# Transformer layer: gated mixer, layer norms, 64-expert mixture plus shared expert

A Trainium2 kernel in Tile, and a series of changes to it. Each change is traced through the code, then its result is given.

The kernel runs a token mixer and first layer norm over 1024 tokens, routes each token to eight of 64 experts, and sums the routed and shared expert outputs in the DRAM tile `acc` before a final layer norm. Expert weights are loaded in three pieces into `raw` tiles (the very first routed piece into `ya` tiles), split into `hi` and `lo` tiles, and used by `Routed`, `Rest` and `Wide` units, whose results `scatter_add` accumulates into `acc`. `Shared` units store `ALPHA` times h plus the shared output for tiles 0 and 1, and `held` covers tiles 4 to 7. Tiles 2 and 3 get `ALPHA` times h from `preset`, and `SharedLast` adds the shared output to their `sums` at the end. Tracked dependencies, slot counts per tag and a manual order on the PE for the routed units order the work.

## The inputs

The reference program's inputs, by name, type and shape:

~~~text
x: float32 [1, 1024, 1024]
w_in: float32 [1, 1024, 2560]
hg_lb_logits: float32 [2, 512]
hg_norm_g: float32 [1, 512]
w_pool: float32 [1, 4, 128, 128]
pool_scale: float32 [1, 512]
w_out: float32 [1, 1024, 1024]
ln1_g: float32 [1, 1024]
ln1_b: float32 [1, 1024]
w_router: float32 [1, 1024, 64]
router_bias: float32 [1, 64]
w_gate: float32 [1, 64, 1024, 256]
w_up: float32 [1, 64, 1024, 256]
w_down: float32 [1, 64, 256, 1024]
ws_gate: float32 [1, 1024, 256]
ws_up: float32 [1, 1024, 256]
ws_down: float32 [1, 256, 1024]
ln2_g: float32 [1, 1024]
ln2_b: float32 [1, 1024]
~~~

## The kernel

This version passes the check below. Parts that the changes do not touch are left out, as marked.

~~~python
import itertools
import math
from contextlib import ExitStack
import concourse.bass as bass
import concourse.tile as tile
from concourse import mybir
from concourse._compat import with_exitstack
F32 = mybir.dt.float32
F32R = mybir.dt.float32r
BF16 = mybir.dt.bfloat16
I32 = mybir.dt.int32
U8 = mybir.dt.uint8
AF = mybir.ActivationFunctionType
ALU = mybir.AluOpType
P = 128
SEQ = 1024
D = 1024
NK = D // P
HEADS = 4
HALF = 512
NC4 = HALF // P
ALPHA = 2.0 ** 0.25
LN_EPS = 1e-5
RMS_EPS = 1e-6
EXPERTS = 64
FF = 256
SLOTS = 1152
DUMMY = 256
BIG = 3.0e38
CAPS = ((2, 192), (4, 176), (4, 160), (4, 152), (4, 148), (8, 144), (8, 136), (30, 128))
CAP = [cap for n, cap in CAPS for _ in range(n)]
SHARED_BY = (2, 2, 2, 4, 4, 4, 8, 8)
REST = [(c, m, P // n) for c, n in enumerate(SHARED_BY) for m in range(n)]
N_REST = len(REST)
WIDE = 152
MAX_BLOCKS = -(-(SEQ - CAP[-1]) // P)
LAST = 4
ROUTE_AT = 2
OUT0_AT = 5
ORDER = ("0 1 2 3 u3 u2 u1 u0", "0 1 u0 u1 2 3 u3 u2")
OUT_ORDER = [0, 1, 2, 4, 5, 6, 7, 3]
POP = (1, 2, 8)
XBANKS = (("lv", "pj", "mi", "pj"), ("lv", "pj"))
AT_END = (2, 3)
SLOTS_HI, SLOTS_LO, SLOTS_RAW = (5, 0), (4, 1), (3, 6)
AHEAD = 4
CALM = 6
BEHIND = 3
IN_RANGE = "ids, counts and blocks are worked out on the chip within these bounds for any scores"
@with_exitstack
def tile_layer(ctx: ExitStack, tc: tile.TileContext, x, w_in, hg_lb_logits, hg_norm_g, w_pool, pool_scale, w_out,
               ln1_g, ln1_b, w_router, router_bias, w_gate, w_up, w_down, ws_gate, ws_up, ws_down, ln2_g, ln2_b, out):
    nc = tc.nc
    PSUM = bass.MemoryType.PSUM
    SP = mybir.EngineType.SP
    x, w_in, w_out, w_pool, out = x[0], w_in[0], w_out[0], w_pool[0], out[0]
    w_router, w_gate, w_up, w_down = w_router[0], w_gate[0], w_up[0], w_down[0]
    const = ctx.enter_context(tc.tile_pool(name="const", bufs=1))
    psum = ctx.enter_context(tc.tile_pool(name="psum", bufs=1, space=PSUM))
    def bank(tag, shape=(P, 512)):
        return psum.tile([P, 512], F32, tag=tag, name=tag, bufs={"pj": 4, "lv": 2, "mi": 2}[tag])
    def split(hi, lo, src, eng=None):
        last_split[0] = nc.scalar.activation(hi, src, AF.Copy)
        (eng or nc.vector).tensor_sub(lo, src, hi.bitcast(F32))
    last_mm = [None]
    last_split = [None]
    def mm3(ps, sh, sl, mh, ml, first, last):
        nc.tensor.matmul(ps, sh, mh, start=first, stop=False)
        nc.tensor.matmul(ps, sh, ml, start=False, stop=False)
        last_mm[0] = nc.tensor.matmul(ps, sl, mh, start=False, stop=last)
    def rsqrt(pool, src, n):
        y = pool.tile([P, n], F32, tag=f"rs_y{n}", name="rs_y", bufs=2)
        t = pool.tile([P, n], F32, tag=f"rs_t{n}", name="rs_t", bufs=2)
# ... lines 74 to 80 left out
    ident = const.tile([P, P], F32, name="ident")
    ones = const.tile([P, P], F32, name="ones")
    nc.vector.memset(ones, 1.0)
    mhalf = const.tile([P, 1], F32, name="mhalf")
    nc.vector.memset(mhalf, -0.5)
    par = const.tile([P, 32], F32, name="par")
    LB, OML, GN, PSC = 0, 4, 8, 12
    rc = ctx.enter_context(tc.tile_pool(name="rc", bufs=1))
    dram = ctx.enter_context(tc.tile_pool(name="dram", bufs=1, space=bass.MemoryType.DRAM))
    tk = ctx.enter_context(tc.tile_pool(name="tk", bufs=1))
    left = ctx.enter_context(ExitStack())
    rt = ctx.enter_context(tc.tile_pool(name="rt", bufs=1, side="right"))
    right = ctx.enter_context(ExitStack())
    b1 = right.enter_context(tc.tile_pool(name="b1", bufs=1, side="right"))
    a1 = left.enter_context(tc.tile_pool(name="a1", bufs=1))
    def t2(tag, bufs, dt=F32, shape=(P, HALF)):
        return a1.tile(list(shape), dt, tag=tag, name=tag, bufs=bufs)
    def rows_tile():
        return tk.tile([P, D], F32, tag="h", name="h", bufs=4)
    def x_parts(k, n):
        t = tk.tile([P, 2 * NK * WIDE], F32R, tag="xt", name="xt", bufs=2)
# ... lines 102 to 109 left out
    jp = b1.tile([P, HALF], I32, tag="mxh", name="jp", bufs=8)[:, :P]
# ... lines 111 to 117 left out
    masks = [a1.tile([P, P], U8, tag=f"mask{i}", name=f"mask{i}", bufs=1) for i in range(5)]
    inv_cnt = a1.tile([P, 16], F32, name="inv_cnt")
# ... lines 120 to 134 left out
    def setup_params():
        ps = bank("mi")
        nc.tensor.transpose(ps[:, :16], stage[0:16, :P], ident[0:16, 0:16])
        raw = const.tile([P, 16], F32, name="rawpar")
        nc.vector.tensor_copy(raw, ps[:, :16])
        mx = const.tile([P, 4], F32, name="mxpar")
        ex = const.tile([P, 8], F32, name="expar")
# ... lines 142 to 151 left out
    wph = a1.tile([P, 4, P], F32R, name="wph")
    wpl = a1.tile([P, 4, P], F32R, name="wpl")
    def load_piece(src, shape, eng=None):
        raw = b1.tile([P, 512], F32, tag="wraw", name="wraw", bufs=3)
        hi = b1.tile([P, 512], F32R, tag="whi", name="whi", bufs=4)
        lo = b1.tile([P, 512], F32R, tag="wlo", name="wlo", bufs=4)
# ... lines 158 to 163 left out
    def out_src(n, k):
        return w_out[k * P:(k + 1) * P, n * 512:(n + 1) * 512].rearrange("(k p) c -> p k c", p=P), (1, 512)
    def order(text):
        return [step for w in text.split() for step in ([("u", int(w[1]))] if w[0] == "u" else [(k, int(w)) for k in "fqvg"])]
    kinds = [order(text) for text in ORDER]
    GROUPS = [[((0, 1, 2, 3), (0,)), ((0, 1, 2, 3), (1,))], [((0, 1), (0, 1)), ((2, 3), (0, 1))]]
    BATCHES = [[(0, 1), (2, 3)], [(0, 1), (2, 3)]]
# ... lines 171 to 189 left out
    carry_u = [a1.tile([P, 16], F32, tag=f"cu{g}", name=f"cu{g}") for g in range(4)]
    S = {}
    def x_transposed(hf, xts):
        xh = [a1.tile([P, 4, HALF], F32R, tag="xh", name="xh", bufs=2) for _ in range(2)]
        xl = [a1.tile([P, 4, HALF], F32R, tag="xl", name="xl", bufs=2) for _ in range(2)]
        xts = xts or [load_x(hf * NC4 + t) for t in range(NC4)]
        n = 0
        for kh, t in [(kh, t) for t in range(NC4) for kh in range(2)] if hf == 0 else [(kh, t) for kh in range(2) for t in range(NC4)]:
            ps = bank(XBANKS[hf][n % len(XBANKS[hf])]).rearrange("p (a b) -> p a b", a=4)
            for k in range(4):
                nc.tensor.transpose(ps[:, k, :], xts[t][:, (kh * 4 + k) * P:(kh * 4 + k + 1) * P], ident)
            c = slice(t * P, (t + 1) * P)
            split(xh[kh][:, :, c], xl[kh][:, :, c], ps)
            n += 1
        return xh, xl
# ... lines 205 to 215 left out
    def blocks(t, lv):
        return t.rearrange("p (n s l) -> p n s l", s=2, l=lv)
    def chunks(t):
        return t.rearrange("p (c t) -> p c t", t=P)
# ... lines 220 to 227 left out
    def make_silu(tag, bufs, ps):
        sg = t2("sg", 1)
        nc.scalar.activation(sg, ps, AF.Sigmoid)
        q = t2(tag, bufs) if tag != "q" else a1.tile([P, NC4, P + P // 2], F32, tag="qq", name="qq", bufs=2)
# ... lines 232 to 286 left out
    def state(hf, h, r):
# ... lines 288 to 296 left out
        s_new = a1.tile([P, NC4, P], F32, tag="S", name="S", bufs=2)
# ... lines 298 to 306 left out
        if hf == 0:
            S[h] = a1.tile([P, P], F32, name=f"S{h}")
            nc.gpsimd.tensor_copy(S[h], prev)
        return r["qp"], states
    def mixed(slot, src_fn):
        m = t2("mix", 1)
        src_fn(m)
        hi = b1.tile([P, HALF], F32R, tag="mxh", name="mxh", bufs=8)
        lo = b1.tile([P, HALF], F32R, tag="mxl", name="mxl", bufs=8)
# ... lines 316 to 363 left out
    lng, lnb = [rt.tile([P, D], F32, tag="yc", name=name, bufs=2) for name in ("lng", "lnb")]
    def row_bcast(dst, src, eng=nc.gpsimd):
        eng.dma_start(dst, bass.AP(tensor=src.tensor, offset=src.offset, ap=[[0, P], [1, src.shape[-1]]]))
    def layer_norm(pool, ts, g, b, hf):
        n = len(ts)
        mv = pool.tile([P, n, 2], F32, tag=f"mv{n}", name="mv", bufs=2)
        var = pool.tile([P, n], F32, tag=f"var{n}", name="var", bufs=2)
        for i, t in enumerate(ts):
            st = pool.tile([P, 2, 6], F32, tag="st", name="st", bufs=2)
# ... lines 373 to 376 left out
        if hf:
            rstd = pool.tile([P, n], F32, tag="rstd", name="rstd", bufs=2)
# ... lines 379 to 389 left out
    def out_project(hf, mx, groups):
        hts = {}
        after = []
        for tiles, cols in groups:
# ... lines 394 to 412 left out
            if cols[-1] == 1:
                batches = [b for b in BATCHES[hf] if b[0] in tiles]
                for batch in batches:
                    pair = [hts[t] for t in batch]
                    layer_norm(rt, pair, lng, lnb, hf)
                    for t in batch:
                        nc.scalar.dma_start(h_ext[(hf * NC4 + t) * P:(hf * NC4 + t + 1) * P, :], hts[t])
                    go = lambda t0=hf * NC4 + batch[0], pair=pair: route(t0, pair)
                    if hf and tiles != groups[-1][0]:
                        after.append(go)
                    else:
                        chosen = go()
        return hf * NC4 + batches[-1][0], chosen
    def route(t0, pair):
        while waiting:
            with tc.issue_after(normed[0].ins):
                send(*waiting.pop())
        chosen = choose(t0, pair)
        if t0 + len(pair) < SEQ // P:
            waiting.append((t0, chosen, slots_of(t0, chosen)))
            if t0 < NC4:
                send(*waiting.pop())
        with tc.issue_after(scored[0].ins):
            preset(t0, pair)
        if t0 == NC4:
            shared_weights()
        return chosen
    h_ext = dram.tile([SEQ + DUMMY, D], F32, name="h_ext")
    acc = dram.tile([SEQ + DUMMY, D], F32, name="acc")
    table = dram.tile([EXPERTS * SLOTS, 2], F32, name="table")
    def setup_dram(z):
        for i in range(DUMMY // P):
            nc.gpsimd.dma_start(h_ext[SEQ + i * P:SEQ + (i + 1) * P, :], z)
            nc.gpsimd.dma_start(acc[SEQ + i * P:SEQ + (i + 1) * P, :], z)
        pad = t2("k", 2).rearrange("p (s o) -> p s o", o=2)[:EXPERTS]
        nc.gpsimd.memset(pad, 0)
        nc.gpsimd.iota(pad[:, :, 0], pattern=[[1, DUMMY]], base=SEQ, channel_multiplier=0, allow_small_or_imprecise_dtypes=True)
        tv = table.rearrange("(e s) o -> e s o", s=SLOTS)
        for c in range(0, SLOTS, DUMMY):
            n = min(DUMMY, SLOTS - c)
            nc.gpsimd.dma_start(tv[:, c:c + n, :], pad[:, :n, :])
    wr = rt.tile([P, NK * P], F32R, tag="xc", name="wr", bufs=2).rearrange("p (k e) -> p k e", k=NK)
    passing = rt.tile([P, NK * P], F32, tag="xc", name="passing", bufs=2)
    places = dict(zip(("lt", "s", "sel", "m8", "gt", "eq", "wscr"), (0, 256, 384, 512, 640, 768, 896, 1024)))
    bias_b = rt.tile([P, EXPERTS], F32, name="bias_b")
    lower = rt.tile([P, 8, 8], F32, name="lower")
    stacked = rt.tile([P, EXPERTS], F32, name="stacked")
    ebase = rt.tile([P, EXPERTS], F32, name="ebase")
    tri = rt.tile([P, P], BF16, name="tri")
    onesb = rc.tile([P, P], BF16, name="onesb")
    pairs = rt.tile([P, SEQ // P, 8, 2], F32, name="pairs")
    slots = rt.tile([P, SEQ // P, 8], I32, name="slots")
    eighth = rc.tile([P, 8], F32, name="eighth")
    sum_c = rc.tile([P, 2], F32, name="sum_c")
    tmp_c = rc.tile([P, 2, 8], F32, name="tmp_c")
    m_sum = rc.tile([P, EXPERTS], BF16, name="m_sum")
    iota_e = rc.tile([P, EXPERTS], F32, name="iota_e")
    wr_raw = b1.tile([P, HALF], F32, tag="mxl", name="wr_raw", bufs=8).rearrange("p (k e) -> p k e", k=NK)
# ... lines 471 to 486 left out
    def rtile(tag, shape, dt=F32):
# ... lines 488 to 490 left out
        return rt.tile([P, 2] + shape, dt, tag=tag, name=tag, bufs=1)
    def choose(t0, hts):
        T = len(hts)
# ... lines 494 to 496 left out
        else:
            both = [wp.tile([P, 2048], F32R, tag=t, name=t, bufs=n[0]).rearrange("p (c a b) -> p c a b", c=2, b=2 * P)
# ... lines 499 to 552 left out
    def slots_of(t0, chosen):
        hts, mb, mk, s = chosen
        T = len(hts)
        pp = bank("mi")[:, :T * EXPERTS].rearrange("p (t e) -> p t e", t=T)
        for t in range(T):
            nc.tensor.matmul(pp[:, t, :], tri, mb[:, t, :], start=True, stop=False)
            if t:
                nc.tensor.matmul(pp[:, t, :], onesb, mb[:, 0, :], start=False, stop=False)
            nc.tensor.matmul(pp[:, t, :], onesb, m_sum, start=False, stop=True)
        wt = rtile("wt", [EXPERTS])
        nc.vector.tensor_mul(wt, mk, s)
        ws = rtile("ws", [])
        nc.vector.tensor_reduce(ws, wt, axis=mybir.AxisListType.X, op=ALU.add)
        nc.vector.reciprocal(ws, ws)
        for t in range(T):
            nc.vector.tensor_scalar(wt[:, t, :], wt[:, t, :], ws[:, t:t + 1], 2.5, op0=ALU.mult, op1=ALU.mult)
        code = rtile("code", [EXPERTS])
        nc.vector.tensor_add(code, pp, ebase[:, None, :].to_broadcast([P, T, EXPERTS]))
        nc.vector.tensor_mul(code, code, mk)
        c8 = rtile("c8", [8])
        for t in range(T):
            nc.vector.max(c8[:, t, :], code[:, t, :])
        if t0 + T < SEQ // P:
            for t in range(T):
                nc.vector.tensor_add(m_sum, m_sum, mb[:, t, :])
        return code, c8, wt
    def send(t0, chosen, placed):
        hts = chosen[0]
        code, c8, wt = placed
        T = len(hts)
        pair = pairs[:, t0:t0 + T]
        scr = rtile("wscr", [EXPERTS])
        ci = slots[:, t0:t0 + T]
        placed_at[0] = nc.vector.tensor_scalar(ci, c8, -1.0, None, op0=ALU.add)
        for t in range(T):
            for j in range(8):
                nc.vector.scalar_tensor_tensor(scr[:, t, :], code[:, t, :], c8[:, t, j:j + 1], wt[:, t, :], op0=ALU.is_equal, op1=ALU.mult,
                                               accum_out=pair[:, t, j, 1:2])
        for t in range(T):
            for j in range(8):
                sc = nc.gpsimd.indirect_dma_start(out=table[:, :], out_offset=bass.IndirectOffsetOnAxis(ap=ci[:, t, j:j + 1], axis=0),
                                                  in_=pair[:, t, j, :], in_offset=None)
                for o in scatters:
                    tc.declare_no_dep(sc.ins, o.ins, reason="each token of an expert has a slot of its own")
                scatters.append(sc)
    def preset(t0, hts):
        for t, ht in enumerate(hts):
            if t0 + t in AT_END:
                nc.scalar.activation(ht, ht, AF.Copy, scale=ALPHA)
                nc.scalar.dma_start(acc[(t0 + t) * P:(t0 + t + 1) * P, :], ht)
    ids_i = rc.tile([1, EXPERTS], I32, name="ids_i")
    nblk = rc.tile([1, EXPERTS], F32, name="nblk")
    nblk_i = rc.tile([1, EXPERTS + 1], I32, name="nblk_i")
    caps_i = rc.tile([1, EXPERTS], I32, name="caps_i")
    idx_a = rc.tile([P, EXPERTS], I32, name="idx_a")
    idx_c = rc.tile([P, len(SHARED_BY)], I32, name="idx_c")
    idx_s = rc.tile([64, N_REST], I32, name="idx_s")
    gate_a = rc.tile([P, EXPERTS], F32, name="gate_a")
    gate_s = rc.tile([64, N_REST], F32, name="gate_s")
    def rank_experts(mb):
        E = EXPERTS
        pc = bank("mi")
        parts = [m_sum] + [mb[:, t, :] for t in range(mb.shape[1])]
        for i, m in enumerate(parts):
            nc.tensor.matmul(pc[:, 0:E], onesb, m, start=i == 0, stop=m is parts[-1])
        for i, m in enumerate(parts):
            nc.tensor.matmul(pc[:E, E:E + 1], m, onesb[:, 0:1], start=i == 0, stop=m is parts[-1])
        cnt = rc.tile([P, 1], F32, name="cnt")
        nc.vector.tensor_copy(cnt[:E], pc[:E, E:E + 1])
        col = rc.tile([P, 2], F32, name="col")
        nc.gpsimd.iota(col[:, 0:1], pattern=[[0, 1]], base=0, channel_multiplier=1, allow_small_or_imprecise_dtypes=True)
        nc.vector.scalar_tensor_tensor(col[:E, 1:2], cnt[:E], float(E), col[:E, 0:1], op0=ALU.mult, op1=ALU.subtract)
        key = rc.tile([P, E], F32, name="key")
        nc.vector.scalar_tensor_tensor(key, pc[:, 0:E], float(E), iota_e, op0=ALU.mult, op1=ALU.subtract)
        rank = rc.tile([P, 1], F32, name="rank")
        nc.vector.tensor_scalar(key[:E], key[:E], col[:E, 1:2], None, op0=ALU.is_gt, op1=ALU.add, accum_out=rank[:E])
        perm = rc.tile([P, E], F32, name="perm")
# ... lines 630 to 634 left out
        loads = rc.tile([1, E], F32, name="loads")
        nc.vector.tensor_copy(loads, p2[0:1, E:2 * E])
        return perm, loads
    def count_blocks(loads):
        E = EXPERTS
        over = rc.tile([1, E], F32, name="over")
# ... lines 641 to 650 left out
        worst = rc.tile([1, 1], F32, name="worst")
        nc.vector.tensor_reduce(worst, nblk, axis=mybir.AxisListType.X, op=ALU.max)
        nc.vector.tensor_copy(nblk_i[:, E:], worst)
    def rank_tables(perm, tmp):
        E = EXPERTS
        lists = tmp[:, :384].rearrange("p (s o) -> p s o", o=2)
        nc.sync.dma_start(lists, table.rearrange("(e s) o -> e s o", s=SLOTS)[:, 0:192, :])
        p3 = bank("mi")
        nc.tensor.matmul(p3[:, 0:E], lists[:, 0:P, 0], perm[:E], start=True, stop=True)
        for i, n in enumerate((64, 32, 16)):
            same = tmp[:, 384 + i * P:512 + i * P]
            nc.gpsimd.tensor_copy(same.rearrange("p (m s) -> p m s", s=n), lists[:, None, P:P + n, 0].to_broadcast([E, P // n, n]))
            nc.tensor.matmul(p3[:, (1 + i) * E:(2 + i) * E], same, perm[:E], start=True, stop=True)
        for q in range(2):
            n = P if q == 0 else 64
            nc.tensor.matmul(p3[:n, (4 + q) * E:(5 + q) * E], lists[:, q * P:q * P + n, 1], perm[:E], start=True, stop=True)
        nc.vector.tensor_copy(idx_a, p3[:, 0:E])
        for i, n in enumerate((64, 32, 16)):
            cs = [c for c, by in enumerate(SHARED_BY) if by == P // n]
            r0 = (1 + i) * E + REST.index((cs[0], 0, n))
            pv = p3[:, r0:r0 + len(cs) * P // n].rearrange("p (c m) -> p c m", c=len(cs))
# ... lines 672 to 684 left out
    def slot(tag, n, shape, dt, early=False):
        if not early:
            turns[tag] = turns.get(tag, -1) + 1
        pool, bufs = (wp, n[0]) if early or turns[tag] % sum(n) >= n[1] else (cp, n[1])
        return pool.tile([P, shape], dt, tag=tag, name=tag, bufs=bufs)
    sent = []
    def load_piece_of(w, j, early=False, into=None, wide=False):
        raw = into or [slot("raw", SLOTS_RAW, 1024, F32, early) for _ in range(2)]
        for q in range(2):
            if j < 2:
                src = w[q].rearrange("(p k) f -> p (k f)", k=NK)[:, j * 1024:(j + 1) * 1024]
            else:
                src = w[2].rearrange("(j p) f -> j p f" if wide else "(p j) f -> j p f", j=2)[q]
            sent.append(nc.sync.dma_start(raw[q], src).ins)
            if not early and len(sent) <= 6 + 2 * CALM and len(sent) > 6 + BEHIND:
                tc.add_manual_dep(sent[-1], sent[-1 - BEHIND].name, mybir.DependencyInfo(mybir.DependencyClass.Sync, mybir.DependencyReason.DATA), reason="the lists of tokens come between")
        return raw
# ... lines 702 to 711 left out
                      raw[kh][q].rearrange("p (k f) -> p k f", k=4)[:, :, j * P:(j + 1) * P])
            yield parts
    def is_wide(r):
        return r is not None and P < CAP[r] <= WIDE
    w_shared = (ws_gate[0], ws_up[0], ws_down[0])
    xT = x_transposed(0, x_first)
    with tc.issue_after(last_split[0].ins):
        for i in range(3):
            prefetch()
    setup_masks()
    def setup_later(after):
        z = rows_tile()
        first = nc.gpsimd.memset(z, 0.0)
        tc.add_manual_dep(first.ins, after.name, mybir.DependencyInfo(mybir.DependencyClass.Sync, mybir.DependencyReason.DATA), reason="the loads that the start needs come first")
        with tc.issue_after(first.ins):
            setup_rest(z)
    def setup_rest(z):
# ... lines 729 to 785 left out
    wp = left.enter_context(tc.tile_pool(name="wp", bufs=1))
    shared = []
    def shared_weights():
        raws = [load_piece_of(w_shared, j, True) for j in range(3)]
        shared.extend(list(split_halves(raws[j], None, True))[-1] for j in range(3))
    t0, chosen = out_project(1, mx[1], GROUPS[1])
    right.close()
    cp = right.enter_context(tc.tile_pool(name="cp", bufs=1, side="right"))
# ... lines 794 to 797 left out
    lists = rt.tile([64, D], F32, tag="yc", name="yc", bufs=2)[:EXPERTS]
# ... lines 799 to 801 left out
    def extra_rows():
        return cp.tile([P, D], F32, tag="xg", name="xg", bufs=3)
# ... lines 804 to 814 left out
    def tokens_c(g, n):
        xc = [rt.tile([P, NK * P], F32R, tag="xc", name="xc", bufs=2) for _ in range(2)]
# ... lines 817 to 824 left out
    def d_w(pieces, j, n):
        return [t[:, j * D + n * 512:j * D + (n + 1) * 512] for t in pieces[2]]
    def swiglu(pg, pu, gate, n):
        sg = wp.tile([P, FF], F32, tag="sg", name="sg", bufs=2)
        nc.scalar.activation(sg[:n], pg, AF.Silu)
        h = wp.tile([P, FF], F32, tag="hh", name="hh", bufs=2)
# ... lines 831 to 841 left out
    def h_tile(tag):
        return wp.tile([P, 2 * P + 64], F32R, tag=tag, name=tag, bufs=2)
    def h_tiles():
        return [h_tile(t) for t in ("hTh", "hTl")]
    class UnitA:
# ... lines 847 to 849 left out
        def y_tile(self):
            return cp.tile([P, D], F32, tag="ya", name="ya", bufs=2)
        def gate_up(self, part):
            if part == 0:
                self.pg = bank("pj")
            for k in range(NK // 2 * part, NK // 2 * (part + 1)):
                wh, wl = gu_w(self.w, k)
                mm3(self.pg[:self.n], *self.x(k), wh, wl, k == 0, k == NK - 1)
            if part:
                self.h = swiglu(self.pg[:self.n, :FF], self.pg[:self.n, FF:], self.gate, self.n)
        def turn(self):
            n = self.n
            ph = h_transposed(self.h, n)
            hT = [t[:, :2 * n] for t in h_tiles()]
            split(*hT, ph)
            self.hT = [t.rearrange("p (j t) -> p j t", j=2) for t in hT]
        def down(self):
            y = self.y_tile()
            for n in range(2):
                ps = bank("pj")
                for j in range(2):
                    wh, wl = d_w(self.w, j, n)
                    mm3(ps[:self.n], self.hT[0][:, j, :], self.hT[1][:, j, :], wh, wl, j == 0, j == 1)
                self.take_y(y[:self.n, n * 512:(n + 1) * 512], ps[:self.n], n)
            self.store(y)
    class Shared(UnitA):
        gate = None
        def __init__(self, t, w):
            self.t, self.w = t, w
        def load(self):
            self.g = extra_rows()
            nc.sync.dma_start(self.g, h_ext[self.t * P:(self.t + 1) * P, :])
        def tokens(self):
            self.xT = tokens_a(self.g, self.n)
        def y_tile(self):
            return self.g
        def take_y(self, y, ps, n):
            nc.vector.scalar_tensor_tensor(y, self.g[:, n * 512:(n + 1) * 512], ALPHA, ps, op0=ALU.mult, op1=ALU.add)
        def store(self, y):
            nc.sync.dma_start(acc[self.t * P:(self.t + 1) * P, :], y)
    class SharedHeld(Shared):
        def load(self):
            self.g, self.held = h_parts[self.t]
        def tokens(self):
            pass
        def x(self, k):
            return self.held[k]
        def gate_up(self, part):
            with tc.issue_after(scored[0].ins):
                super().gate_up(part)
    class SharedLast(Shared):
        def y_tile(self):
            return sums[self.t]
        def take_y(self, y, ps, n):
            nc.vector.tensor_add(y, y, ps)
        def store(self, y):
            pass
    class Routed(UnitA):
        def __init__(self, r):
            self.r = r
            self.n = min(CAP[r], P)
        def load(self):
            self.g = rows_tile()
            gather(self.g[:self.n], idx_a[:self.n, self.r:self.r + 1])
        def tokens(self):
            self.xT = tokens_a(self.g, self.n)
            self.gate = gate_a[:self.n, self.r:self.r + 1]
        def take_y(self, y, ps, n):
            nc.scalar.activation(y, ps, AF.Copy)
        def store(self, y):
            self.sent = scatter_add(y[:self.n], idx_a[:self.n, self.r:self.r + 1])
    class Rest:
        def __init__(self, r, lead, routed):
            self.r, self.routed = r, routed
            self.c, self.m, self.n = REST[r]
            self.lead = lead if self.m else self
        def load(self):
            if self.m == 0:
                self.g = gather(extra_rows(), idx_c[:, self.c:self.c + 1])
        def tokens(self):
            if self.m == 0:
                self.xc = tokens_c(self.g, self.n)
            self.xT = self.lead.xc[self.m]
            self.gate = gate_s[:, self.r:self.r + 1]
        def gate_up(self, part):
            n = self.n
            if part == 0:
                self.pg = bank("pj")
            pg = self.pg
            for k in range(NK // 2 * part, NK // 2 * (part + 1)):
                wh, wl = gu_w(self.w, k)
                x = self.xT[:, k].rearrange("p s t -> p (s t)")
                nc.tensor.matmul(pg[:2 * n], x, wh, start=k == 0, stop=False)
                nc.tensor.matmul(pg[:2 * n], x, wl, start=False, stop=k == NK - 1)
            if part == 0:
                return
            f = rt.tile([64, D], F32, tag="yc", name="fold", bufs=2)[:, :2 * FF]
            nc.scalar.activation(f[:n], pg[n:2 * n], AF.Copy)
            nc.vector.tensor_add(f[:n], f[:n], pg[0:n])
            self.h = swiglu(f[:n, :FF], f[:n, FF:], self.gate, n)
        def turn(self):
            n = self.n
            ph = h_transposed(self.h, n).rearrange("p (j t) -> p j t", j=2)
            self.hT = h_tile("hTh")[:, :4 * n].rearrange("p (j s t) -> p j s t", j=2, s=2)
            split(self.hT[:, :, 0], self.hT[:, :, 1], ph)
        def down(self):
            n, cut = self.n, CAP[self.r] - P
            y = rt.tile([64, D], F32, tag="yc", name="yc", bufs=2)
            for half in range(2):
                ps = bank("pj")
                for j in range(2):
                    h = self.hT[:, j].rearrange("p s t -> p (s t)")
                    for i, w in enumerate(d_w(self.w, j, half)):
                        nc.tensor.matmul(ps[:2 * n], h, w, start=j + i == 0, stop=j + i == 2)
                yn = y[:n, half * 512:(half + 1) * 512]
                nc.scalar.activation(yn, ps[n:2 * n], AF.Copy)
                nc.vector.tensor_add(yn, yn, ps[0:n])
            s = scatter_add(y[:cut], idx_s[:cut, self.r:self.r + 1])
            tc.declare_no_dep(s.ins, self.routed.sent.ins, reason="one expert's tokens are distinct")
    class Wide:
        def __init__(self, r, lead):
            self.r = r
            self.c, self.m, self.span = REST[r]
            self.n = CAP[r]
            self.lead = lead if self.m else self
        def load(self):
            self.g = gather(rows_tile(), idx_a[:, self.r:self.r + 1])
            if self.m == 0:
                self.gx = gather(extra_rows(), idx_c[:, self.c:self.c + 1])
        def tokens(self):
            xt = x_parts(NK, self.n)
            transposed(self.g, P, lambda kh, ps: split(xt[:, kh * 4:kh * 4 + 4, 0, :P], xt[:, kh * 4:kh * 4 + 4, 1, :P], ps))
            if self.m == 0:
                self.xc = tokens_c(self.gx, self.span)
            nc.gpsimd.tensor_copy(xt[:, :, :, P:], self.lead.xc[self.m][:, :, :, :self.n - P])
            self.xt = xt
        def gate_up(self, part):
            n = self.n
            if part == 0:
                self.hT = h_tiles()
            ps = [bank("pj") for _ in range(2)]
            for k in range(NK):
                x = self.xt[:, k].rearrange("p s t -> p (s t)")
                for q in range(2):
                    wh, wl = [t.rearrange("p (q k f) -> p q k f", q=2, k=NK)[:, q, k] for t in self.w[part]]
                    products = [(wh, 2 * n), (wl, n)][::-1 if k == NK - 1 else 1]
                    for i, (w, cols) in enumerate(products):
                        nc.tensor.matmul(ps[q][:, :cols], w, x[:, :cols], start=k + i == 0, stop=k + i == NK)
            g, u = [wp.tile([P, FF], F32, tag=t, name=t, bufs=2)[:, :n] for t in ("sg", "hh")]
            for t, p in zip((g, u), ps):
                nc.scalar.activation(t, p[:, n:2 * n], AF.Copy)
                nc.vector.tensor_add(t, t, p[:, :n])
            nc.scalar.activation(g, g, AF.Silu)
            nc.vector.tensor_mul(u, u, g)
            hT = self.hT[part]
            nc.gpsimd.memset(hT[:, n:P + 32].bitcast(F32), 0.0)
            split(hT[:, :P], hT[:, P + 64:], u[:, :P])
            split(hT[:, P:n], hT[:, P + 32:n + 32], u[:, P:], nc.gpsimd)
        def turn(self):
            pass
        def down(self):
            r, n, cut = self.r, self.n, self.n - P
            y = cp.tile([P, D], F32, tag="ya", name="ya", bufs=2)
            rest = rt.tile([64, D], F32, tag="yc", name="yc", bufs=2)
            for half in range(2):
                ps = bank("pj")
                for j in range(2):
                    mm3(ps, self.hT[j][:, :P], self.hT[j][:, P + 64:], *d_w(self.w, j, half), j == 0, j == 1)
                nc.scalar.activation(y[:, half * 512:(half + 1) * 512], ps, AF.Copy, scale=gate_a[:, r:r + 1])
            sent = scatter_add(y, idx_a[:, r:r + 1])
            for half in range(2):
                ps = bank("pj")
                for j in range(2):
                    h = self.hT[j][:, P:n + 32]
                    for i, w in enumerate(d_w(self.w, j, half)):
                        nc.tensor.matmul(ps[:cut + 32], h, w, start=j + i == 0, stop=j + i == 2)
                yn = rest[:cut, half * 512:(half + 1) * 512]
                nc.scalar.activation(yn, ps[32:32 + cut], AF.Copy)
                nc.vector.tensor_add(yn, yn, ps[:cut])
            nc.gpsimd.tensor_scalar(rest[:cut], rest[:cut], gate_s[:cut, r:r + 1], None, op0=ALU.mult)
            s = scatter_add(rest[:cut], idx_s[:cut, r:r + 1])
            tc.declare_no_dep(s.ins, sent.ins, reason="one expert's tokens are distinct")
    def scatter_add(y, idx):
        return nc.gpsimd.indirect_dma_start(out=acc[:, :], out_offset=bass.IndirectOffsetOnAxis(ap=idx, axis=0),
                                            in_=y, in_offset=None, compute_op=ALU.add)
    singles = list(range(N_REST, EXPERTS))
    order_r = []
    for r in range(N_REST):
        order_r.append(r)
        while len(singles) > LAST and (len(singles) - LAST) * N_REST > (EXPERTS - N_REST - LAST) * (N_REST - 1 - r):
            order_r.append(singles.pop(0))
    order_r += singles
    def routed_weights(r):
        e = nc.values_load(ids_i[0:1, r:r + 1], engines=[SP], min_val=0, max_val=EXPERTS - 1, skip_runtime_bounds_check_because=IN_RANGE)
        return [w[bass.ds(e, 1)].rearrange("o a b -> (o a) b") for w in (w_gate, w_up, w_down)]
    spare = [lambda: [cp.tile([P, D], F32, tag="ya", name="ya", bufs=2) for _ in range(2)]]
    def piece_loads():
        for r in order_r + [None]:
            w = w_shared if r is None else routed_weights(r)
            for j in range(3):
                yield load_piece_of(w, j, into=spare.pop(0)() if spare else None, wide=is_wide(r))
    loads = piece_loads()
    loaded = []
    def load_pieces(n):
        loaded.extend(itertools.islice(loads, n))
    weights = [[] for _ in range(EXPERTS + 1)]
    def half_splits():
        for r, w in zip(order_r + [None], weights):
            for j in range(3):
                if j < 2 and is_wide(r):
                    if j == 0:
                        raw = [loaded.pop(0) for _ in range(2)]
                    halves, n = split_columns(raw, j), 2 * j
                else:
                    halves, n = split_halves(loaded.pop(0)), 1
                for q, parts in enumerate(halves):
                    if q:
                        w.append(parts)
                        load_pieces(n)
                    yield
    steps = half_splits()
    def split_ahead(n):
        for _ in range(n):
            next(steps, None)
    held = [SharedHeld(t, shared) for t in range(NC4, SEQ // P)]
    units = [Shared(t, shared) for t in range(NC4) if t not in AT_END]
    n_shared = len(units)
    lead = None
    for r in order_r:
        if is_wide(r):
            units.append(Wide(r, lead))
            lead = units[-1].lead
            continue
        a = Routed(r)
        units.append(a)
        if r < N_REST:
            units.append(Rest(r, lead, a))
            lead = units[-1].lead
    n_loaded = [0]
    def load_to(n):
        while n_loaded[0] < min(n, len(units)):
            if n_loaded[0] == n_shared:
                rank_tables(perm, lists)
            units[n_loaded[0]].load()
            n_loaded[0] += 1
    load_to(2)
# ... lines 1096 to 1103 left out
    used = iter(weights)
    def step(u, unit):
        if isinstance(unit, (Routed, Wide)):
            unit.w = next(used)
        elif u >= n_shared:
            unit.w = units[u - 1].w
        if u < n_shared:
            n = 2 * (u + 2 == n_shared)
        else:
            n = 2 if isinstance(unit, Wide) or isinstance(unit, Routed) and unit.r >= N_REST else 1
        unit.gate_up(0)
        if isinstance(unit, (Shared, Rest, Wide)) or unit.r >= N_REST:
            split_ahead(n)
        if u:
            units[u - 1].turn()
        load_to(u + 3)
        if u + 1 < len(units):
            units[u + 1].tokens()
        split_ahead(n if isinstance(unit, (Shared, Rest)) else 2)
        unit.gate_up(1)
        if u:
            units[u - 1].down()
        split_ahead(n)
    load_pieces(AHEAD)
    for u in range(n_shared):
        step(u, units[u])
    with tc.manual_schedule(engines={mybir.EngineType.PE}):
        for u in range(n_shared, len(units)):
            step(u, units[u])
    split_ahead(6)
    shared = weights[-1]
    ln2 = slot("hi", SLOTS_HI, 2048, F32)
    lng2, lnb2 = ln2[:, :D], ln2[:, D:]
    row_bcast(lng2, ln2_g[0], nc.sync)
    row_bcast(lnb2, ln2_b[0], nc.sync)
    last = [SharedLast(t, shared) for t in AT_END]
    for unit in last:
        unit.load()
    units[-1].turn()
    last[0].tokens()
    units[-1].down()
    last[0].gate_up(0)
    last[1].tokens()
    last[0].gate_up(1)
    last[1].gate_up(0)
    def overflow_block(e_sp, start):
        pair = rt.tile([P, 2], F32, name="o_pair")
        ix = rt.tile([P, 1], I32, name="o_ix")
        tv = table.rearrange("(e s) o -> e s o", s=SLOTS)
        nc.sync.dma_start(pair, tv[bass.ds(e_sp, 1), bass.ds(start, P), :].rearrange("o p c -> p (o c)"))
        nc.vector.tensor_copy(ix, pair[:, 0:1])
        wg = [slot("lo", SLOTS_LO, 2048, F32, True).rearrange("p (k f) -> p k f", k=NK) for _ in range(2)]
        wd = slot("lo", SLOTS_LO, 2048, F32, True).rearrange("p (j d) -> p j d", j=2)
        for m, w in enumerate((w_gate, w_up)):
            nc.sync.dma_start(wg[m], w[bass.ds(e_sp, 1)].rearrange("o (p k) f -> p (o k) f", k=NK))
        nc.sync.dma_start(wd, w_down[bass.ds(e_sp, 1)].rearrange("o (p j) d -> p (o j) d", j=2))
        g = gather(extra_rows(), ix[:, 0:1])
        gate = pair[:, 1:2]
        xc = [rt.tile([P, NK * P], F32, tag="xc", name="xc", bufs=2) for _ in range(2)]
        xT = xc[0].rearrange("p (k t) -> p k t", k=NK)
        gv = g.rearrange("p (m k) -> p k m", k=NK)
        for kh in range(2):
            ps = bank("lv")
            for k in range(4):
                nc.tensor.transpose(ps[:, k * P:(k + 1) * P], gv[:, kh * 4 + k, :], ident)
            nc.scalar.activation(xT[:, kh * 4:kh * 4 + 4, :].rearrange("p k t -> p (k t)"), ps, AF.Copy)
        pg = bank("pj")
        for m in range(2):
            for k in range(NK):
                nc.tensor.matmul(pg[:, m * FF:(m + 1) * FF], xT[:, k, :], wg[m][:, k, :], start=k == 0, stop=k == NK - 1)
        h = swiglu(pg[:, :FF], pg[:, FF:], gate, P)
        ph = h_transposed(h, P)
        hT = xc[1][:, :2 * P].rearrange("p (j t) -> p j t", j=2)
        nc.scalar.activation(hT.rearrange("p j t -> p (j t)"), ph, AF.Copy)
        y = cp.tile([P, D], F32, tag="ya", name="ya", bufs=2)
        for n in range(2):
            py = bank("pj")
            for j in range(2):
                nc.tensor.matmul(py, hT[:, j, :], wd[:, j, n * 512:(n + 1) * 512], start=j == 0, stop=j == 1)
            nc.vector.tensor_copy(y[:, n * 512:(n + 1) * 512], py)
        scatter_add(y, ix[:, 0:1])
    def load_i(t, lo, hi, engines):
        return nc.values_load(t, engines=engines, min_val=lo, max_val=hi, skip_runtime_bounds_check_because=IN_RANGE)
    worst = load_i(nblk_i[0:1, EXPERTS:EXPERTS + 1], 0, MAX_BLOCKS, mybir.ALL_ENGINES)
    with tc.If(worst > 0):
        with tc.For_i(0, EXPERTS) as r:
            blocks_r = load_i(nblk_i[0:1, bass.ds(r, 1)], 0, MAX_BLOCKS, mybir.ALL_ENGINES)
            e_sp = load_i(ids_i[0:1, bass.ds(r, 1)], 0, EXPERTS - 1, [SP])
            cap_sp = load_i(caps_i[0:1, bass.ds(r, 1)], CAP[-1], CAP[0], [SP])
            with tc.For_i(0, blocks_r) as b:
                start = nc.s_assert_within(cap_sp + b * P, CAP[-1], SLOTS - P, skip_runtime_bounds_check_because=IN_RANGE)
                overflow_block(e_sp, start)
    squared = [None]
    sums = {}
    def load_sum(t):
        sums[t] = slot("raw", SLOTS_RAW, 1024, F32)
        nc.sync.dma_start(sums[t], acc[t * P:(t + 1) * P, :])
    def finish(t):
        y = sums[t]
        sm = rt.tile([P, 4], F32, tag="sm", name="sm", bufs=8)
        scr = cp.tile([P, D], F32, tag="ya", name="ya", bufs=2)
        nc.scalar.activation(scr, y, AF.Copy, scale=1.0 / D, accum_out=sm[:, 0:1])
        nc.gpsimd.tensor_scalar(sm[:, 2:3], sm[:, 0:1], -1.0, None, op0=ALU.mult)
        squared[0] = nc.scalar.activation(scr, y, AF.Square, bias=sm[:, 2:3], accum_out=sm[:, 1:2])
        nc.gpsimd.tensor_scalar(sm[:, 1:2], sm[:, 1:2], 1.0 / D, LN_EPS, op0=ALU.mult, op1=ALU.add)
        nc.gpsimd.tensor_tensor(sm[:, 3:4], sm[:, 1:2], mhalf, op=ALU.pow)
        nc.vector.scalar_tensor_tensor(y, y, sm[:, 0:1], lng2, op0=ALU.subtract, op1=ALU.mult)
        nc.vector.scalar_tensor_tensor(y, y, sm[:, 3:4], lnb2, op0=ALU.mult, op1=ALU.add)
        nc.sync.dma_start(out[t * P:(t + 1) * P, :], y)
    for t in range(SEQ // P):
        load_sum(t)
    finish(0)
    with tc.issue_after(squared[0].ins):
        last[1].gate_up(1)
    finish(1)
    with tc.issue_after(squared[0].ins):
        last[0].turn()
    finish(4)
    finish(5)
    with tc.issue_after(squared[0].ins):
        last[0].down()
    with tc.issue_after(squared[0].ins):
        last[1].turn()
    finish(2)
    with tc.issue_after(squared[0].ins):
        last[1].down()
    finish(6)
    finish(7)
    finish(3)
_INS = ["x", "w_in", "hg_lb_logits", "hg_norm_g", "w_pool", "pool_scale", "w_out", "ln1_g", "ln1_b", "w_router", "router_bias",
        "w_gate", "w_up", "w_down", "ws_gate", "ws_up", "ws_down", "ln2_g", "ln2_b"]
def kernel(**inputs):
    import numpy as np
    import concourse.bacc as bacc
    from concourse.bass_utils import run_bass_kernel_spmd
    nc = bacc.Bacc("TRN2", target_bir_lowering=False, num_devices=1)
    arrays, args = {}, []
    for name in _INS:
        a = np.ascontiguousarray(inputs[name])
        arrays[f"in_{name}_dram"] = a
        args.append(nc.dram_tensor(f"in_{name}_dram", a.shape, mybir.dt.from_np(a.dtype), kind="ExternalInput").ap())
    args.append(nc.dram_tensor("out_0_dram", (1, SEQ, D), F32, kind="ExternalOutput").ap())
    with tile.TileContext(nc) as tc:
        tile_layer(tc, *args)
    r = run_bass_kernel_spmd(nc, [arrays], core_ids=[0])
    return r.results[0]["out_0_dram"]
~~~

## The check

Each version is built for the chip and then run in the instruction-level simulator with its race detector on. The run must end, and the outputs must be finite and agree with the reference within bounds. A version can fail by a data race (a PSUM bank conflict among them), a semaphore race, a deadlock, NaN or inf, wrong values, a read of memory that it has not written, or a refusal by the build. The simulator fills memory that was never written with NaN and refuses most reads of bytes that still belong to an earlier tile. Tile gives a tile its slot at its first write; tiles of one tag take their slots in the order in which the code first writes them, while other ready work may be reordered; a deadlock over slots is found when the kernel is built.

## Change 1, to the kernel above

~~~diff
--- before.py
+++ after.py
@@ -1052,9 +1052,9 @@
     loaded = []
     def load_pieces(n):
         loaded.extend(itertools.islice(loads, n))
-    weights = [[] for _ in range(EXPERTS + 1)]
+    weights = [[] for _ in range(EXPERTS)]
     def half_splits():
-        for r, w in zip(order_r + [None], weights):
+        for r, w in zip(order_r, weights):
             for j in range(3):
                 if j < 2 and is_wide(r):
                     if j == 0:
@@ -1072,7 +1072,7 @@
         for _ in range(n):
             next(steps, None)
     held = [SharedHeld(t, shared) for t in range(NC4, SEQ // P)]
-    units = [Shared(t, shared) for t in range(NC4) if t not in AT_END]
+    units = [Shared(t, shared) for t in range(NC4)]
     n_shared = len(units)
     lead = None
     for r in order_r:
~~~

The change drops the final entry from `weights` and from the loop in `half_splits`, and makes `units` hold a `Shared` unit for all four tiles instead of skipping `AT_END`. Two things are to be checked: whether `shared = weights[-1]` holds the shared expert's pieces when `SharedLast` reads them, and whether each `AT_END` row of `acc` and `sums` receives the shared expert's output exactly once.

`weights` has 64 lists, and `zip(order_r, weights)` pairs the last one with `order_r[-1]`, which is rank 63 because `order_r += singles` appends the last four ranks. `half_splits` puts that routed expert's three pieces there. `piece_loads` still loads `w_shared` for `None`, but `steps` ends before splitting it. So `shared = weights[-1]` is the gate, up and down weights of the rank-63 expert.

`Shared(2, shared)` and `Shared(3, shared)` were built with the earlier list that `shared_weights` filled. Their `take_y` forms `ALPHA` times h plus the true shared output, and `store` writes it to rows 256 to 511 of `acc`, over the rows from `preset`. The shared term is thus present once before the scatters.

Then `SharedLast` runs both tiles through the rank-63 weights with `gate = None`, and `nc.vector.tensor_add(y, y, ps)` adds the result to `sums[2]` and `sums[3]`. All 256 rows carry an ungated output of a foreign expert into `finish`, so tiles 2 and 3 come out wrong.

Verdict: it gives wrong values.

Result: the version gave wrong values.

~~~text
output 0 (1, 1024, 1024): relative error 4.789e-02 (under 2e-2 is asked for); farthest at (0, 308, 697): -8.975164413452148 for -7.521968364715576
~~~

## Change 2, to the kernel above

~~~diff
--- before.py
+++ after.py
@@ -41,7 +41,6 @@
 OUT_ORDER = [0, 1, 2, 4, 5, 6, 7, 3]
 POP = (1, 2, 8)
 XBANKS = (("lv", "pj", "mi", "pj"), ("lv", "pj"))
-AT_END = (2, 3)
 SLOTS_HI, SLOTS_LO, SLOTS_RAW = (5, 0), (4, 1), (3, 6)
 AHEAD = 4
 CALM = 6
@@ -432,8 +431,6 @@
             waiting.append((t0, chosen, slots_of(t0, chosen)))
             if t0 < NC4:
                 send(*waiting.pop())
-        with tc.issue_after(scored[0].ins):
-            preset(t0, pair)
         if t0 == NC4:
             shared_weights()
         return chosen
@@ -595,11 +592,6 @@
                 for o in scatters:
                     tc.declare_no_dep(sc.ins, o.ins, reason="each token of an expert has a slot of its own")
                 scatters.append(sc)
-    def preset(t0, hts):
-        for t, ht in enumerate(hts):
-            if t0 + t in AT_END:
-                nc.scalar.activation(ht, ht, AF.Copy, scale=ALPHA)
-                nc.scalar.dma_start(acc[(t0 + t) * P:(t0 + t + 1) * P, :], ht)
     ids_i = rc.tile([1, EXPERTS], I32, name="ids_i")
     nblk = rc.tile([1, EXPERTS], F32, name="nblk")
     nblk_i = rc.tile([1, EXPERTS + 1], I32, name="nblk_i")
@@ -654,7 +646,7 @@
     def rank_tables(perm, tmp):
         E = EXPERTS
         lists = tmp[:, :384].rearrange("p (s o) -> p s o", o=2)
-        nc.sync.dma_start(lists, table.rearrange("(e s) o -> e s o", s=SLOTS)[:, 0:192, :])
+        nc.gpsimd.dma_start(lists, table.rearrange("(e s) o -> e s o", s=SLOTS)[:, 0:192, :])
         p3 = bank("mi")
         nc.tensor.matmul(p3[:, 0:E], lists[:, 0:P, 0], perm[:E], start=True, stop=True)
         for i, n in enumerate((64, 32, 16)):
@@ -712,7 +704,7 @@
                       raw[kh][q].rearrange("p (k f) -> p k f", k=4)[:, :, j * P:(j + 1) * P])
             yield parts
     def is_wide(r):
-        return r is not None and P < CAP[r] <= WIDE
+        return P < CAP[r] <= WIDE
     w_shared = (ws_gate[0], ws_up[0], ws_down[0])
     xT = x_transposed(0, x_first)
     with tc.issue_after(last_split[0].ins):
@@ -897,13 +889,6 @@
         def gate_up(self, part):
             with tc.issue_after(scored[0].ins):
                 super().gate_up(part)
-    class SharedLast(Shared):
-        def y_tile(self):
-            return sums[self.t]
-        def take_y(self, y, ps, n):
-            nc.vector.tensor_add(y, y, ps)
-        def store(self, y):
-            pass
     class Routed(UnitA):
         def __init__(self, r):
             self.r = r
@@ -1044,17 +1029,17 @@
         return [w[bass.ds(e, 1)].rearrange("o a b -> (o a) b") for w in (w_gate, w_up, w_down)]
     spare = [lambda: [cp.tile([P, D], F32, tag="ya", name="ya", bufs=2) for _ in range(2)]]
     def piece_loads():
-        for r in order_r + [None]:
-            w = w_shared if r is None else routed_weights(r)
+        for r in order_r:
+            w = routed_weights(r)
             for j in range(3):
                 yield load_piece_of(w, j, into=spare.pop(0)() if spare else None, wide=is_wide(r))
     loads = piece_loads()
     loaded = []
     def load_pieces(n):
         loaded.extend(itertools.islice(loads, n))
-    weights = [[] for _ in range(EXPERTS + 1)]
+    weights = [[] for _ in range(EXPERTS)]
     def half_splits():
-        for r, w in zip(order_r + [None], weights):
+        for r, w in zip(order_r, weights):
             for j in range(3):
                 if j < 2 and is_wide(r):
                     if j == 0:
@@ -1072,7 +1057,7 @@
         for _ in range(n):
             next(steps, None)
     held = [SharedHeld(t, shared) for t in range(NC4, SEQ // P)]
-    units = [Shared(t, shared) for t in range(NC4) if t not in AT_END]
+    units = [Shared(t, shared) for t in range(NC4)]
     n_shared = len(units)
     lead = None
     for r in order_r:
@@ -1130,22 +1115,12 @@
     with tc.manual_schedule(engines={mybir.EngineType.PE}):
         for u in range(n_shared, len(units)):
             step(u, units[u])
-    split_ahead(6)
-    shared = weights[-1]
     ln2 = slot("hi", SLOTS_HI, 2048, F32)
     lng2, lnb2 = ln2[:, :D], ln2[:, D:]
     row_bcast(lng2, ln2_g[0], nc.sync)
     row_bcast(lnb2, ln2_b[0], nc.sync)
-    last = [SharedLast(t, shared) for t in AT_END]
-    for unit in last:
-        unit.load()
     units[-1].turn()
-    last[0].tokens()
     units[-1].down()
-    last[0].gate_up(0)
-    last[1].tokens()
-    last[0].gate_up(1)
-    last[1].gate_up(0)
     def overflow_block(e_sp, start):
         pair = rt.tile([P, 2], F32, name="o_pair")
         ix = rt.tile([P, 1], I32, name="o_ix")
@@ -1193,7 +1168,6 @@
             with tc.For_i(0, blocks_r) as b:
                 start = nc.s_assert_within(cap_sp + b * P, CAP[-1], SLOTS - P, skip_runtime_bounds_check_because=IN_RANGE)
                 overflow_block(e_sp, start)
-    squared = [None]
     sums = {}
     def load_sum(t):
         sums[t] = slot("raw", SLOTS_RAW, 1024, F32)
@@ -1204,7 +1178,7 @@
         scr = cp.tile([P, D], F32, tag="ya", name="ya", bufs=2)
         nc.scalar.activation(scr, y, AF.Copy, scale=1.0 / D, accum_out=sm[:, 0:1])
         nc.gpsimd.tensor_scalar(sm[:, 2:3], sm[:, 0:1], -1.0, None, op0=ALU.mult)
-        squared[0] = nc.scalar.activation(scr, y, AF.Square, bias=sm[:, 2:3], accum_out=sm[:, 1:2])
+        nc.scalar.activation(scr, y, AF.Square, bias=sm[:, 2:3], accum_out=sm[:, 1:2])
         nc.gpsimd.tensor_scalar(sm[:, 1:2], sm[:, 1:2], 1.0 / D, LN_EPS, op0=ALU.mult, op1=ALU.add)
         nc.gpsimd.tensor_tensor(sm[:, 3:4], sm[:, 1:2], mhalf, op=ALU.pow)
         nc.vector.scalar_tensor_tensor(y, y, sm[:, 0:1], lng2, op0=ALU.subtract, op1=ALU.mult)
@@ -1212,24 +1186,8 @@
         nc.sync.dma_start(out[t * P:(t + 1) * P, :], y)
     for t in range(SEQ // P):
         load_sum(t)
-    finish(0)
-    with tc.issue_after(squared[0].ins):
-        last[1].gate_up(1)
-    finish(1)
-    with tc.issue_after(squared[0].ins):
-        last[0].turn()
-    finish(4)
-    finish(5)
-    with tc.issue_after(squared[0].ins):
-        last[0].down()
-    with tc.issue_after(squared[0].ins):
-        last[1].turn()
-    finish(2)
-    with tc.issue_after(squared[0].ins):
-        last[1].down()
-    finish(6)
-    finish(7)
-    finish(3)
+    for t in range(SEQ // P):
+        finish(t)
 _INS = ["x", "w_in", "hg_lb_logits", "hg_norm_g", "w_pool", "pool_scale", "w_out", "ln1_g", "ln1_b", "w_router", "router_bias",
         "w_gate", "w_up", "w_down", "ws_gate", "ws_up", "ws_down", "ln2_g", "ln2_b"]
 def kernel(**inputs):
~~~

The change removes `AT_END`, `preset` and `SharedLast`, runs all four early tiles as `Shared` units, moves the `lists` load to the gpsimd queue and finishes tiles in order. Two things are to be checked: whether every row of `acc` is written by `Shared.store` before any `scatter_add` reaches it, and whether `hi`, `lo` and `raw` slots are still taken and freed in a workable order.

`units` now holds `Shared` for tiles 0 to 3; `held`, with the inherited `store`, covers tiles 4 to 7, and `setup_dram` writes rows 1024 to 1279. `step(u)` calls `units[u - 1].down()`, so unit 3 stores in `step(4)`, and the first `scatter_add` comes from unit 4 in `step(5)`. Both write `acc`, so the scatter waits for the stores. `rank_tables` runs in `step(2)`, before unit 4 gathers; its load of `lists` is a plain copy, still ordered by its dependency on `table`.

`hi` has five slots in `wp`, three of them held by the shared pieces. `step(2)` splits the first expert's three; the third waits for `units[3].gate_up(0)`, which needs no routed piece. `lo` drains alike, because shared pieces 0 and 1 fall free in `step(3)`.

`step(2)` draws six halves and each expert's steps six more, 390 against 64 × 3 × 2 = 384, so every `raw` pair is split. Eight `load_sum` turns in a cycle of nine take distinct slots.

Verdict: it passes the check.

Result: the version passed the check.

## Change 3, to the kernel above

~~~diff
--- before.py
+++ after.py
@@ -1130,8 +1130,6 @@
     with tc.manual_schedule(engines={mybir.EngineType.PE}):
         for u in range(n_shared, len(units)):
             step(u, units[u])
-    split_ahead(6)
-    shared = weights[-1]
     ln2 = slot("hi", SLOTS_HI, 2048, F32)
     lng2, lnb2 = ln2[:, :D], ln2[:, D:]
     row_bcast(lng2, ln2_g[0], nc.sync)
~~~

The change deletes `split_ahead(6)` and the rebinding of `shared` to `weights[-1]`, so `SharedLast` receives the list that `shared_weights` filled. Two things are to be checked: whether the tiles in that list still own their `hi` and `lo` slots when `SharedLast` reads them, and whether the shared expert's last `raw` loads are left unsplit and, if so, whether later `slot` calls can be served.

`shared_weights` splits with the early flag, which sends its pieces to `wp`: three of five `hi` slots and three of four `lo` slots. `SharedLast` reads them after the routed loop, from `xg` rows filled in code order behind all routed ones. They still own their slots then, so all routed experts share one `lo` slot in `wp` and one in `cp`, which serves one turn in five.

Rank 0 takes `lo` turns 0 to 2, and of these only turn 0 is in `cp`; piece 2 takes over the `wp` slot from piece 1. The next expert in `order_r` is rank 34, whose piece 0 is turn 3, so its `lo` waits for that `wp` slot. Rank 0's piece 2 is last read by `down` of its `Rest` unit, in `step(4)`. `tc.manual_schedule` keeps `gate_up(0)` of rank 34, which opens `step(4)`, ahead of that on the PE, and it needs the `lo` of rank 34's piece 0. The circle is closed.

`step` draws 390 halves for 65 × 3 × 2, so no shared load is left unsplit. The blocked piece keeps its `raw` pair, whose `tensor_sub` cannot write `lo`, and later `raw`, `h` and `xg` loads run out of slots behind it.

Verdict: it deadlocks.

Result: the version deadlocked.

~~~text
DeadlockException: Deadlock detected!
Tile h_5960 (needed by I-5963, InstDMACopy from kernel.py::800) is waiting for a slot of tag 'h' (without tag= or offset=, a tile's tag is its name) of pool 'tk' (bufs=4); all of that tag's slots are held by h_5408, h_5596, h_5672, h_5864.
Tile xg_7644 (needed by I-7647, InstDMACopy from kernel.py::800) is waiting for a slot of tag 'xg' (without tag= or offset=, a tile's tag is its name) of pool 'cp' (bufs=3); all of that tag's slots are held by xg_5768, xg_6320, xg_6764.
Tile hi_5382 (needed by I-5384, InstActivation from kernel.py::63) is waiting for a slot of tag 'hi' (without tag= or offset=, a tile's tag is its name) of pool 'wp' (bufs=5); all of that tag's slots are held by hi_4431, hi_4437, hi_4443, hi_5208, hi_5339.
[cut]
~~~

## Change 4, to the kernel above

~~~diff
--- before.py
+++ after.py
@@ -432,8 +432,6 @@
             waiting.append((t0, chosen, slots_of(t0, chosen)))
             if t0 < NC4:
                 send(*waiting.pop())
-        with tc.issue_after(scored[0].ins):
-            preset(t0, pair)
         if t0 == NC4:
             shared_weights()
         return chosen
@@ -595,11 +593,6 @@
                 for o in scatters:
                     tc.declare_no_dep(sc.ins, o.ins, reason="each token of an expert has a slot of its own")
                 scatters.append(sc)
-    def preset(t0, hts):
-        for t, ht in enumerate(hts):
-            if t0 + t in AT_END:
-                nc.scalar.activation(ht, ht, AF.Copy, scale=ALPHA)
-                nc.scalar.dma_start(acc[(t0 + t) * P:(t0 + t + 1) * P, :], ht)
     ids_i = rc.tile([1, EXPERTS], I32, name="ids_i")
     nblk = rc.tile([1, EXPERTS], F32, name="nblk")
     nblk_i = rc.tile([1, EXPERTS + 1], I32, name="nblk_i")
~~~

The change removes `preset` and its call in `route`, which scaled the `AT_END` tiles of h by `ALPHA` and stored them into `acc`. Two things are to be checked: whether the `AT_END` rows of `acc` hold written values before `scatter_add` accumulates into them, and whether `sums` for those tiles contains the `ALPHA` times h term when `SharedLast.take_y` adds to it.

`units` skips `AT_END`, so `Shared.store` writes tiles 0 and 1, `held` covers tiles 4 to 7, and `SharedLast.store` is `pass`. Rows 256 to 511 of `acc` had their plain store in `preset`, and it is gone. `scatter_add` uses `compute_op=ALU.add`; the Trainium skill's DMA page says an accumulating DMA reads its destination and writes it later. Those rows hold the simulator's NaN fill, and NaN plus any expert's output is NaN, however many experts add to a row.

`load_sum(2)` copies 128 rows of 1024 elements from `acc` into `sums[2]`, every one NaN. This precedes `last[0].down()`, so the NaN is met first.

`SharedLast.take_y` is `nc.vector.tensor_add(y, y, ps)`, without the `ALPHA` factor on `self.g` that `Shared.take_y` applies. The residual term is therefore a second fault: it would be missing even over zeroed rows. On a chip the rows would start from whatever the memory held and still lack the residual, so the harm is not confined to the simulator's rule.

Verdict: it produces NaN or inf.

Result: the version produced NaN or inf.

~~~text
NonfiniteError: acc_114 has 131072 nan elements, 100%
~~~

## Change 5, to the kernel above

~~~diff
--- before.py
+++ after.py
@@ -1204,7 +1204,7 @@
         scr = cp.tile([P, D], F32, tag="ya", name="ya", bufs=2)
         nc.scalar.activation(scr, y, AF.Copy, scale=1.0 / D, accum_out=sm[:, 0:1])
         nc.gpsimd.tensor_scalar(sm[:, 2:3], sm[:, 0:1], -1.0, None, op0=ALU.mult)
-        squared[0] = nc.scalar.activation(scr, y, AF.Square, bias=sm[:, 2:3], accum_out=sm[:, 1:2])
+        nc.scalar.activation(scr, y, AF.Square, bias=sm[:, 2:3], accum_out=sm[:, 1:2])
         nc.gpsimd.tensor_scalar(sm[:, 1:2], sm[:, 1:2], 1.0 / D, LN_EPS, op0=ALU.mult, op1=ALU.add)
         nc.gpsimd.tensor_tensor(sm[:, 3:4], sm[:, 1:2], mhalf, op=ALU.pow)
         nc.vector.scalar_tensor_tensor(y, y, sm[:, 0:1], lng2, op0=ALU.subtract, op1=ALU.mult)
@@ -1212,24 +1212,8 @@
         nc.sync.dma_start(out[t * P:(t + 1) * P, :], y)
     for t in range(SEQ // P):
         load_sum(t)
-    finish(0)
-    with tc.issue_after(squared[0].ins):
-        last[1].gate_up(1)
-    finish(1)
-    with tc.issue_after(squared[0].ins):
-        last[0].turn()
-    finish(4)
-    finish(5)
-    with tc.issue_after(squared[0].ins):
-        last[0].down()
-    with tc.issue_after(squared[0].ins):
-        last[1].turn()
-    finish(2)
-    with tc.issue_after(squared[0].ins):
-        last[1].down()
-    finish(6)
-    finish(7)
-    finish(3)
+    for t in range(SEQ // P):
+        finish(t)
 _INS = ["x", "w_in", "hg_lb_logits", "hg_norm_g", "w_pool", "pool_scale", "w_out", "ln1_g", "ln1_b", "w_router", "router_bias",
         "w_gate", "w_up", "w_down", "ws_gate", "ws_up", "ws_down", "ln2_g", "ln2_b"]
 def kernel(**inputs):
~~~

The change replaces the interleaved ending with a plain loop of `finish(t)`, dropping the calls to `last[1].gate_up(1)` and to `turn` and `down` of both `last` units. Two things are to be checked: whether `sums[2]` and `sums[3]` include the shared expert's output before `finish` normalizes them, and whether the `pj` bank and tiles that the remaining `gate_up` calls write need no later instruction.

`preset` stores only `ALPHA` times h in rows 256 to 511 of `acc`, and the scatters add the routed experts. For these two tiles the shared output reaches `sums` in `SharedLast.take_y`, where `nc.vector.tensor_add(y, y, ps)` is called from `down()`. The new ending calls `down()` on neither `last` unit. `load_sum(2)` and `load_sum(3)` therefore bring residual plus routed terms, and `finish(2)` and `finish(3)` normalize rows that lack the shared expert altogether.

`last[0].gate_up(1)` closes its group and `swiglu` writes an `hh` tile with no reader. `last[1].gate_up(0)` issues k 0 to 3 into a `pj` bank without a final `stop`. The Trainium skill's PSUM page says `last_mm` has no observable effect on hardware. A tile without readers is released after its writes, and the kernel ends normally. What remains is finite output with 256 of the 1024 rows wrong.

Verdict: it gives wrong values.

Result: the version gave wrong values.

~~~text
output 0 (1, 1024, 1024): relative error 4.806e-02 (under 2e-2 is asked for); farthest at (0, 323, 551): 0.9327706098556519 for -0.4658348858356476
~~~
